# Recurrent, attention, Fourier and feed-forward layers over 256 tokens

A Trainium2 kernel in Tile, and a series of changes to it. Each change is traced through the code, then its result is given.

The kernel carries 256 tokens, as two tiles of 128 rows, through a mixer with recurrent and attention branches, feed-forward layers, attention over a context and a Fourier mixing step. Weight units arrive by DMA in a three-slot "w" ring, are split into high and low float32r parts by ScalarE and VectorE, and each product is three TensorE matmuls in `mm3`. The PSUM banks are divided into three "ps", four "acc" and one "bg", and SBUF tiles share slots by tag. `outer_c` accumulates its pieces in the four "acc" banks and finishes token tile 0 first, so that `after(0)` can run beside the remaining matmuls of token tile 1. Order comes from the tracked reads and writes of each tile: a tile gets its slot at its first write, once every access of the slot's earlier tile has ended.

## The inputs

The reference program's inputs, by name, type and shape:

~~~text
x: float32 [1, 256, 1024]
p: float32 [2, 1, 256, 256]
ffn1_norm: float32 [2, 1024]
ffn1_w_in: float32 [2, 1024, 5632]
ffn1_w_out: float32 [2, 2816, 1024]
mix_norm: float32 [2, 1024]
w_in: float32 [2, 1024, 7176]
merge_b: float32 [2, 2048]
conv_w: float32 [2, 4, 1024]
conv_b: float32 [2, 1024]
rg_wa: float32 [2, 16, 64, 64]
rg_ba: float32 [2, 1024]
rg_wx: float32 [2, 16, 64, 64]
rg_bx: float32 [2, 1024]
rg_lambda: float32 [2, 1024]
f_b: float32 [2, 8]
q_norm: float32 [2, 128]
k_norm: float32 [2, 128]
w_rnn_out: float32 [2, 1024, 1024]
w_attn_out: float32 [2, 1024, 1024]
w_o: float32 [2, 1024, 1024]
ffn2_norm: float32 [2, 1024]
ffn2_w_in: float32 [2, 1024, 5632]
ffn2_w_out: float32 [2, 2816, 1024]
ple_norm: float32 [2, 1024]
ple_w_gate: float32 [2, 1024, 1024]
ple_b_gate: float32 [2, 1024]
ple_w_proj: float32 [2, 256, 1024]
final_norm: float32 [1024]
c_2: float32 [1, 1024]
ctx_2: float32 [1, 256, 1024]
c_ctx_2: float32 [1024]
mod_w_2: float32 [2, 1024, 6144]
mod_b_2: float32 [2, 6144]
norm_g_2: float32 [2, 4, 1024]
attn_w_in_2: float32 [1, 1024, 2048]
attn_w_out_2: float32 [1, 1024, 1024]
q_norm_g_2: float32 [1, 128]
k_norm_g_2: float32 [1, 128]
sink_2: float32 [1, 4]
fourier_w_out_2: float32 [1, 1024, 1024]
ffn_w_up_2: float32 [2, 1024, 5632]
ffn_conv_w_2: float32 [2, 3, 5632]
ffn_conv_b_2: float32 [2, 5632]
ffn_w_down_2: float32 [2, 2816, 1024]
~~~

## The kernel

This version passes the check below. Parts that the changes do not touch are left out, as marked.

~~~python
import math
from contextlib import ExitStack
import numpy as np
import concourse.bass as bass
import concourse.tile as tile
from concourse import mybir
from concourse.masks import make_identity
F32 = mybir.dt.float32
F32R = mybir.dt.float32r
I32 = mybir.dt.int32
AF = mybir.ActivationFunctionType
ALU = mybir.AluOpType
PSUM = bass.MemoryType.PSUM
P = 128
S = 256
D = 1024
DFF = 2816
NH = 8
HD = 128
CTX = 256
EPS = 1e-6
BIG = 3.0e38
N_UNITS = 610
N_MOD_UNITS = 224
ROWS = ["ffn1_norm", "mix_norm", "ffn2_norm", "ple_norm", "ple_b_gate"]
ROW_FINAL = 10
SLOTS = {"a": 22, "r": 9, "y": 8, "g": 4, "t": 4, "row": 4, "bg": 3, "xn": 4}
BANKS = {"ps": 3, "acc": 4, "bg": 1}
UNIT = 1024
N_W, N_SPLIT = 3, 5
TAIL = 4
C_MB, C_CW, C_CB, C_BA, C_BX, C_LAM, C_FB, C_QG, C_KG = 0, 16, 48, 56, 64, 72, 80, 81, 82
C_L1 = 83
C_FCW, C_FCB = 2 * C_L1, 2 * C_L1 + 132
C_L2 = 176
C_C = 2 * C_L1 + 2 * C_L2
C_CC = C_C + 8
N_COLS = C_CC + 8
class Kernel:
    def __init__(self, tc, A, out):
        self.tc, self.nc, self.A, self.out = tc, tc.nc, A, out
        self.specs, self.mod_specs = [], []
        self.uid = 0
    def nm(self, s):
        self.uid += 1
        return f"{s}_{self.uid}"
    def t(self, tag, shape, dt=F32, bufs=1):
        return self.pool.tile(shape, dt, tag=tag, name=self.nm(tag), bufs=bufs)
    def m2(self, tag, dt=F32):
        return self.t(tag, [P, 512], dt, SLOTS[tag])
    def sm(self, n, dt=F32):
        return self.t("sm" + self.stream, [P, 16], dt, 16)[:, :n]
    def ps(self, tag="ps"):
        return self.psp.tile([P, 512], F32, tag=tag, name=self.nm(tag), bufs=BANKS[tag])
    def raw_unit(self, spec):
        i = len(self.specs)
        self.specs.append(spec)
        w = self.t("w", [P, UNIT], F32, N_W)
        self.nc.sync.dma_start(w, self.A["W"][i])
        return w
    def split(self, w):
        wh = self.t("wh", [P, UNIT], F32R, N_SPLIT)
        self.nc.scalar.copy(wh, w)
        wl = self.t("wl", [P, UNIT], F32R, N_SPLIT)
        self.nc.vector.tensor_tensor(wl, w, wh.bitcast(F32), ALU.subtract)
        return wh, wl
    def unit(self, name, layer, r0, nk, c0, ncol):
        wh, wl = self.split(self.raw_unit((name, layer, r0, nk, c0, ncol)))
        return (
            wh.rearrange("p (k c) -> p k c", k=nk),
            wl.rearrange("p (k c) -> p k c", k=nk),
        )
    def units_a(self, name, layer, c0):
        return [self.unit(name, layer, 256 * j, 2, c0, 512) for j in range(4)]
    def units_b(self, name, layer, c0):
        return [self.unit(name, layer, 0, 8, c0 + P * j, P) for j in range(2)]
    def unit_c(self, name, layer, kc):
        wh, wl = self.unit(name, layer, P * kc, 1, 0, D)
        return wh[:, 0], wl[:, 0]
    def mm3(self, ps, ah, al, bh, bl, start, stop):
        mm = self.nc.tensor.matmul
        mm(ps, ah, bh, start=start, stop=False)
        mm(ps, ah, bl, start=False, stop=False)
        mm(ps, al, bh, start=False, stop=stop)
    def group_a(self, xT, t, us):
        xh, xl = xT
        ps = self.ps()
        tk = slice(t * P, t * P + P)
        for kc in range(8):
            wh, wl = us[kc // 2]
            self.mm3(ps, xh[:, kc, tk], xl[:, kc, tk], wh[:, kc % 2], wl[:, kc % 2], kc == 0, kc == 7)
        return ps
    def group_a2(self, xT, us):
        xh, xl = xT
        ps = [self.ps(), self.ps()]
        for kc in range(8):
            wh, wl = us[kc // 2]
            for t in range(2):
                tk = slice(t * P, t * P + P)
                self.mm3(ps[t], xh[:, kc, tk], xl[:, kc, tk], wh[:, kc % 2], wl[:, kc % 2], kc == 0, kc == 7)
        return ps
    def group_b(self, xT, u):
        ps = self.ps()
        for j in range(2):
            wh, wl = u[j]
            for kc in range(8):
                xh, xl = xT(kc)
                self.mm3(ps[:, j * S : j * S + S], wh[:, kc], wl[:, kc], xh, xl, kc == 0, kc == 7)
        return ps
    def outer_c(self, name, layer, pieces, after, tail=TAIL):
        n = len(pieces)
        acc = [[self.ps("acc"), self.ps("acc")] for _ in range(2)]
        us = {}
        def step(kc, t):
            if kc not in us:
                us[kc] = self.unit_c(name, layer, kc)
            wh, wl = us[kc]
            ph, pl = pieces[kc]
            tk = slice(t * P, t * P + P)
            for hf in range(2):
                c = slice(hf * 512, hf * 512 + 512)
                self.mm3(acc[t][hf], ph[:, tk], pl[:, tk], wh[:, c], wl[:, c],
                         kc == 0, kc == n - 1)
        tail = min(tail, n)
        for kc in range(n - tail):
            step(kc, 0)
            step(kc, 1)
        for t in range(2):
            for kc in range(n - tail, n):
                step(kc, t)
            after(t, acc[t])
    def hi_lo(self, src, hi, lo, eng=None):
        self.nc.scalar.copy(hi, src)
        (eng or self.nc.vector).tensor_tensor(lo, src, hi.bitcast(F32), ALU.subtract)
    def rsqrt(self, v, n):
        nc = self.nc
        i, y, vm, t = self.sm(n, I32), self.sm(n), self.sm(n), self.sm(n)
        nc.vector.tensor_scalar(i, v.bitcast(I32), 1, None, ALU.logical_shift_right)
        nc.vector.tensor_scalar(y.bitcast(I32), i, -1, 0x5F3759DF, ALU.mult, ALU.add)
        nc.vector.tensor_scalar(vm, v, -0.5, None, ALU.mult)
        for _ in range(3):
            if n == 1:
                nc.vector.scalar_tensor_tensor(t, y, y, vm, ALU.mult, ALU.mult)
            else:
                nc.vector.tensor_tensor(t, y, y, ALU.mult)
                nc.vector.tensor_tensor(t, t, vm, ALU.mult)
            nc.vector.scalar_tensor_tensor(y, t, 1.5, y, ALU.add, ALU.mult)
        return y
    def rstd2(self, halves, junk):
        nc = self.nc
        s, v = self.sm(2), self.sm(1)
        for j in range(2):
            nc.scalar.activation(junk[j], halves[j], AF.Square, accum_out=s[:, j : j + 1])
        nc.vector.tensor_tensor(v, s[:, 0:1], s[:, 1:2], ALU.add)
        nc.vector.tensor_scalar(v, v, 1.0 / D, EPS, ALU.mult, ALU.add)
        return self.rsqrt(v, 1)
    def head_rstd(self, ps, nh):
        nc = self.nc
        s, v = self.sm(nh), self.sm(nh)
        for h in range(nh):
            junk = self.t("jk", [P, HD], F32, 2)
            nc.scalar.activation(junk, ps[:, h * HD : h * HD + HD], AF.Square, accum_out=s[:, h : h + 1])
        nc.vector.tensor_scalar(v, s, 1.0 / HD, EPS, ALU.mult, ALU.add)
        return self.rsqrt(v, nh)
    def row(self, src, tag="row"):
        r = [self.m2(tag), self.m2(tag)]
        for j in range(2):
            self.nc.sync.dma_start(r[j], src[:, j * 512 : j * 512 + 512].to_broadcast([P, 512]))
        return r
    def prow(self, name, layer):
        k = ROW_FINAL if layer is None else 2 * ROWS.index(name) + layer
        return self.row(self.A["rows"][k : k + 1, :])
    def normed(self, x, g, sh=None):
        nc = self.nc
        xn = [self.m2("xn"), self.m2("xn")]
        r = self.rstd2(x, xn)
        for j in range(2):
            nc.vector.scalar_tensor_tensor(xn[j], x[j], r, g[j], ALU.mult, ALU.mult)
            if sh is not None:
                nc.vector.tensor_tensor(xn[j], xn[j], sh[j], ALU.add)
        return xn
    def transpose4(self, src, tag="ps"):
        ps = self.ps(tag)
        for c in range(4):
            self.nc.tensor.transpose(ps[:, c * P : c * P + P], src[:, c * P : c * P + P], self.ident)
        return ps
    def to_xT(self, xn, xT, t):
        for j in range(2):
            ps = self.transpose4(xn[j])
            o = (slice(None), slice(4 * j, 4 * j + 4), slice(t * P, t * P + P))
            self.hi_lo(ps.rearrange("p (k c) -> p k c", k=4), xT[0][o], xT[1][o])
    def new_xT(self):
        return [self.t(f"xT{i}", [P, 8, S], F32R, 1) for i in range(2)]
    def norm_T(self, g, sh=None):
        xT = self.new_xT()
        def tile_(t):
            self.to_xT(self.normed(self.x[t], g, sh), xT, t)
        return xT, tile_
    def add_scaled(self, f):
        def up(t, acc):
            for hf in range(2):
                x = self.x[t][hf]
                self.nc.vector.scalar_tensor_tensor(x, acc[hf], f, x, ALU.mult, ALU.add)
        return up
    def ffn_up(self, name, layer, xT, act, nxt=lambda: None):
        nc = self.nc
        pieces = {}
        ug = self.units_a(name, layer, 0)
        uu = self.units_a(name, layer, DFF)
        sides = []
        for us in (ug, uu):
            pT = [self.ps("acc"), self.ps("acc")]
            pair = self.group_a2(xT, us) if us is uu else None
# ... lines 214 to 228 left out
        return [pieces[c] for c in range(22)]
    def parts(self, h, tag, eng=None):
        hi, lo = self.m2(tag, F32R), self.m2(tag, F32R)
        self.hi_lo(h, hi, lo, eng)
        return [(hi[:, j * S : j * S + S], lo[:, j * S : j * S + S]) for j in range(2)]
    def swiglu(self, g, u, c):
        nc = self.nc
        s = self.m2("r")
        nc.scalar.activation(s, g, AF.Silu)
        h = self.m2("r")
        nc.vector.tensor_tensor(h, s, u, ALU.mult)
        return self.parts(h, "a", nc.gpsimd)
    def col(self, k, n=1):
        return self.cols[:, k : k + n]
    def softplus_neg(self, lam):
# ... lines 244 to 253 left out
        return lp
    def log1p_half(self, out, e, mk):
        nc = self.nc
        n = e.shape[1]
        z, z2, q = mk(n), mk(n), mk(n)
        k = e.shape[0]
        z, z2, q = z[:k], z2[:k], q[:k]
        nc.vector.tensor_scalar(z, e, 2.0, None, ALU.add)
        nc.vector.reciprocal(z, z)
        nc.vector.tensor_tensor(z, z, e, ALU.mult)
        nc.vector.tensor_tensor(z2, z, z, ALU.mult)
        nc.vector.tensor_scalar(q, z2, 1.0 / 17, None, ALU.mult)
        for d in (15, 13, 11, 9, 7, 5, 3):
            nc.vector.scalar_tensor_tensor(q, q, 1.0 / d, z2, ALU.add, ALU.mult)
        nc.vector.scalar_tensor_tensor(out, q, 1.0, z, ALU.add, ALU.mult)
    def decay(self, layer, xT):
        nc = self.nc
        base = C_L1 * layer
        w = self.raw_unit(("f", layer))
        wh, wl = self.split(w)
        ps = self.ps("bg")
        for kc in range(8):
            c = slice(kc * P, kc * P + P)
            self.mm3(ps[:, :S], wh[:, c], wl[:, c], xT[0][:, kc], xT[1][:, kc], kc == 0, kc == 7)
        mk = lambda n: self.m2("r")[:8, :n]
        f, na, e, lp = mk(S), mk(S), mk(S), mk(S)
        nc.scalar.activation(f, ps[:8, :S], AF.Identity, bias=self.cols[:8, base + C_FB : base + C_FB + 1])
        nc.vector.scalar_tensor_tensor(na, f, -1.0, f, ALU.mult, ALU.min)
        nc.scalar.activation(e, na, AF.Exp)
        self.log1p_half(lp, e, mk)
        nc.vector.tensor_scalar(f, f, 0.0, None, ALU.min)
        nc.vector.scalar_tensor_tensor(f, lp, -2.0, f, ALU.mult, ALU.add)
        d = mk(S)
        nc.vector.tensor_tensor_scan(d, self.ones[:8, :], f, 0.0, ALU.mult, ALU.add)
        ds = self.dsc.tile([8, S], F32, tag="dsc", name=self.nm("dsc"))
        nc.sync.dma_start(ds, d)
        dk = []
        for j in range(4):
            m = self.m2("y")
            nc.sync.dma_start(
                m, ds[2 * j : 2 * j + 2, :].rearrange("(o h) s -> o (h s)", o=1).to_broadcast([P, 512]))
            dk.append(m.rearrange("p (h s) -> p h s", h=2))
        pd = self.ps("bg")
        for t in range(2):
            nc.tensor.transpose(pd[:, t * 8 : t * 8 + 8], d[:, t * P : t * P + P], self.ident[:8, :8])
        dq = self.sm(16)
        nc.vector.tensor_copy(dq, pd[:, :16])
        d0 = []
        for j in range(2):
            m = self.m2("y").rearrange("p (h s) -> p h s", h=4)
            for jj in range(2):
                q = dq[:, 4 * j + 2 * jj : 4 * j + 2 * jj + 2]
                nc.vector.tensor_tensor(m[:, 2 * jj : 2 * jj + 2], dk[2 * j + jj][:, :, :P],
                                        q.rearrange("p (h o) -> p h o", o=1).to_broadcast([P, 2, P]),
                                        ALU.subtract)
            nc.gpsimd.affine_select(m, m, [[0, 4], [-1, P]], ALU.is_ge, BIG, base=0, channel_multiplier=1)
            d0.append(m)
        for j in range(4):
# ... lines 312 to 317 left out
    def heads_T(self, src, scale=None):
        nc = self.nc
        ps = self.transpose4(src, "acc")
        o = self.m2("a")
        if scale is None:
            nc.scalar.copy(o, ps)
        else:
            nc.scalar.activation(o, ps, AF.Copy, scale=scale)
        return o
    def mixer(self, layer, xT, after):
# ... lines 328 to 330 left out
        R, A_ = 2048, 5120
# ... lines 332 to 335 left out
        for which, c0 in ((0, R), (1, R + 1024), (2, R + 2048)):
            for g in range(2):
                us = self.units_a(name, layer, c0 + 512 * g)
                pair = self.group_a2(xT, us) if which or g else None
                for t in range(2):
                    ps = pair[t] if pair else self.group_a(xT, t, us)
                    if which == 2:
                        o = self.m2("a")
                        nc.scalar.copy(o, ps)
                        v[2 * g + t] = o
                        continue
                    self.stream = "q"
                    o = self.m2("t")
                    r = self.head_rstd(ps, 4)
                    nc.vector.tensor_tensor(
                        o.rearrange("p (h d) -> p h d", h=4), ps.rearrange("p (h d) -> p h d", h=4),
                        r.rearrange("p (h o) -> p h o", o=1).to_broadcast([P, 4, HD]), ALU.mult)
                    qk[which][2 * g + t] = self.heads_T(o, self.qkg[layer] if which == 0 else None)
            if which == 0:
                mask = self.decay(layer, xT)
        yT, oT, gates = [], [], []
        for b in range(2):
            self.stream = "r"
            st = self.recurrent(layer, xf, b, gates)
            self.stream = "a"
            for hp in (2 * b, 2 * b + 1):
                oT += self.attend_pair(hp, qk, v, mask)
            yT += self.recurrent_end(st)
        mT, sigs = [], []
        def merge_gates(i):
            sig = []
            for w in range(2):
                ps = self.group_b(xf, self.units_b(name, layer, A_ + 8 + 1024 * w + 256 * i))
                m = self.m2("g")
                for j in range(2):
                    sl = slice(j * S, j * S + S)
                    k = base + C_MB + 8 * w + 2 * i + j
                    nc.scalar.activation(m[:, sl], ps[:, sl], AF.Tanh, scale=0.5, bias=self.colh[:, k : k + 1])
                sig.append(m)
            sigs.append(sig)
        merge_gates(0)
        merge_gates(1)
        for i in range(4):
            sig = sigs[i]
            pa = self.group_b(lambda kc: yT[kc], self.units_b("w_rnn_out", layer, 256 * i))
            nc.vector.scalar_tensor_tensor(sig[0], sig[0], 1.0, pa, ALU.add, ALU.mult)
            pb = self.group_b(lambda kc: oT[kc], self.units_b("w_attn_out", layer, 256 * i))
            nc.vector.scalar_tensor_tensor(sig[1], sig[1], 1.0, pb, ALU.add, ALU.mult)
            nc.vector.tensor_tensor(sig[0], sig[0], sig[1], ALU.add)
            mT += self.parts(sig[0], "a")
            if i < 2:
                merge_gates(i + 2)
        self.stream = "n"
        self.outer_c("w_o", layer, mT, after)
    def recurrent(self, layer, xf, b, gates):
        nc = self.nc
        base = C_L1 * layer
        rxc, thr, thi, tv, rg = [], [], [], [], []
        for i in (2 * b, 2 * b + 1):
            ps = self.group_b(xf, self.units_b("w_in", layer, 256 * i))
            m = self.m2("r")
            for j in range(2):
                c = 2 * i + j
                p_, o = ps[:, j * S : j * S + S], m[:, j * S : j * S + S]
                cw = lambda k: self.col(base + C_CW + 8 * k + c)
                nc.scalar.activation(o, p_, AF.Identity, scale=cw(3), bias=self.col(base + C_CB + c))
                for k in range(1, 4):
                    nc.vector.scalar_tensor_tensor(o[:, k:], p_[:, : S - k], cw(3 - k), o[:, k:],
                                                   ALU.mult, ALU.add)
            rxc.append(m)
        for gi, (lst, cb) in enumerate(((thr, C_BA), (thi, C_BX))):
            w = self.t("gate", [P, 512], F32, 1)
            nc.sync.dma_start(w, self.A["gates"][layer, gi, b])
            for i in range(2):
                ps = self.ps("bg")
                m = self.m2("r")
                for j in range(2):
                    c = 4 * b + 2 * i + j
                    sl = slice(j * S, j * S + S)
                    nc.tensor.matmul(ps[:, sl], w[:, (2 * i + j) * P : (2 * i + j + 1) * P], rxc[i][:, sl],
                                     start=True, stop=True)
                    nc.scalar.activation(m[:, sl], ps[:, sl], AF.Tanh, scale=0.5,
                                         bias=self.colh[:, base + cb + c : base + cb + c + 1])
                lst.append(m)
        for i in range(2):
            tt, ee = self.m2("r"), thr[i]
            for j in range(2):
                c = 8 * layer + 4 * b + 2 * i + j
                sl = slice(j * S, j * S + S)
                p2, n4 = self.sp2[:, c : c + 1], self.sp4n[:, c : c + 1]
                nc.scalar.activation(tt[:, sl], thr[i][:, sl], AF.Tanh, scale=p2, bias=p2)
                nc.scalar.activation(ee[:, sl], thr[i][:, sl], AF.Exp, scale=n4, bias=n4)
            nc.vector.scalar_tensor_tensor(rxc[i], thi[i], 1.0, rxc[i], ALU.add, ALU.mult)
            nc.vector.scalar_tensor_tensor(rxc[i], ee, 1.0, rxc[i], ALU.add, ALU.mult)
            nc.vector.scalar_tensor_tensor(thi[i], ee, 1.0, tt, ALU.add, ALU.mult)
            nc.vector.tensor_scalar(thi[i], thi[i], -1.0, 1.0, ALU.mult, ALU.add)
            tv.append(tt)
        for i in range(2):
            ps = self.group_b(xf, self.units_b("w_in", layer, 1024 + 512 * b + 256 * i))
            m = self.m2("r")
            nc.scalar.copy(m, ps)
            rg.append(m)
        return rxc, thi, tv, rg
    def recurrent_end(self, st):
        nc = self.nc
        rxc, a, tv, rg = st
        for m in tv:
            nc.scalar.activation(m, m, AF.Sqrt)
        for m in rg:
            nc.scalar.activation(m, m, AF.Gelu_apprx_tanh)
        out = []
        for i in range(2):
            nc.vector.tensor_tensor(rxc[i], rxc[i], tv[i], ALU.mult)
            for j in range(2):
                sl = slice(j * S, j * S + S)
                nc.vector.tensor_tensor_scan(tv[i][:, sl], a[i][:, sl], rxc[i][:, sl], 0.0, ALU.mult, ALU.add)
            nc.vector.scalar_tensor_tensor(rg[i], tv[i], 0.5, rg[i], ALU.mult, ALU.mult)
            out += self.parts(rg[i], "y", nc.gpsimd)
        return out
    def attend_pair(self, hp, qk, v, mask):
        nc = self.nc
        po = self.ps("acc")
        for hh in range(2):
            h = 2 * hp + hh
            hs = slice((h % 4) * HD, (h % 4) * HD + HD)
            g = 2 * (h // 4)
            pT = self.ps("acc")
            for t in range(2):
                ps = self.ps("acc")
                for kt in range(t + 1):
                    nc.tensor.matmul(ps[:, kt * P : kt * P + P], qk[0][g + t][:, hs], qk[1][g + kt][:, hs],
                                     start=True, stop=True)
                e = self.softmax(ps[:, : (t + 1) * P], mask[t][h])
                for kt in range(t + 1):
                    nc.tensor.transpose(pT[:, (t + kt) * P : (t + kt) * P + P], e[:, kt * P : kt * P + P], self.ident)
            pv = self.m2("t")
            nc.scalar.copy(pv[:, : 3 * P], pT[:, : 3 * P])
            o = po[:, hh * S : hh * S + S]
            nc.tensor.matmul(o[:, :P], v[g][:, hs], pv[:, :P], start=True, stop=True)
            nc.tensor.matmul(o[:, P:], v[g][:, hs], pv[:, P : 2 * P], start=True, stop=False)
            nc.tensor.matmul(o[:, P:], v[g + 1][:, hs], pv[:, 2 * P : 3 * P], start=False, stop=True)
        return self.parts(po, "a")
    def softmax(self, ps, mask, init=-BIG):
# ... lines 479 to 485 left out
        else:
            nc.vector.tensor_tensor_reduce(e, ps, mask, 1.0, init, ALU.subtract, ALU.max, m)
            nc.vector.tensor_scalar(nm, m, -1.0, None, ALU.mult)
            nc.scalar.activation(e, e, AF.Exp, bias=nm, accum_out=s)
        if not isinstance(init, float):
            es = self.sm(1)
            nc.scalar.activation(es, init, AF.Exp, bias=nm)
            nc.vector.tensor_tensor(s, s, es, ALU.add)
        r = self.sm(1)
        nc.vector.reciprocal(r, s)
        nc.vector.tensor_scalar(e, e, r, None, ALU.mult)
        return e
    def ple_begin(self, layer):
        nc = self.nc
        pt = self.m2("g")
        nc.sync.dma_start(pt, self.A["pT"][layer])
        pp = self.parts(pt, "g")
        us = [self.unit_c("ple_w_proj", layer, k) for k in range(2)]
        res = []
        for t in range(2):
            tk = slice(t * P, t * P + P)
            for hf in range(2):
                c = slice(hf * 512, hf * 512 + 512)
                ps = self.ps("bg")
                for k in range(2):
                    self.mm3(ps, pp[k][0][:, tk], pp[k][1][:, tk], us[k][0][:, c], us[k][1][:, c], k == 0, k == 1)
                o = self.m2("y")
                nc.scalar.copy(o, ps)
                res.append(o)
        return res
    def ple(self, layer, xT, brow, after):
        nc = self.nc
        pp = self.ple_begin(layer)
        for g in range(2):
            us = self.units_a("ple_w_gate", layer, 512 * g)
            for t in range(2):
                ps = self.group_a(xT, t, us)
                th = self.m2("r")
                nc.vector.tensor_tensor(th, ps, brow[g], ALU.add)
                nc.scalar.activation(th, th, AF.Tanh, scale=0.5)
                nc.vector.scalar_tensor_tensor(th, th, 1.0, pp[2 * t + g], ALU.add, ALU.mult)
                x = self.x[t][g]
                nc.vector.scalar_tensor_tensor(x, th, 0.5, x, ALU.mult, ALU.add)
                if g == 1:
                    after(t)
    def mods_group(self, layer, g, sc, dst):
        nc = self.nc
        acc = self.m2("bg")
        for q in range(8):
            i = len(self.mod_specs)
            self.mod_specs.append((layer, q, g))
            w = self.t("wm", [P, 512], F32, 2)
            nc.sync.dma_start(w, self.A["M"][i])
            o = acc if q == 0 else w
            nc.gpsimd.tensor_tensor(o, w, sc[:, q : q + 1].to_broadcast([P, 512]), ALU.mult)
            if q:
                nc.gpsimd.tensor_tensor(acc, acc, w, ALU.add)
        ah, al = self.m2("bg", F32R), self.m2("bg", F32R)
        self.hi_lo(acc, ah, al, nc.gpsimd)
        ps = self.ps("bg")
        nc.tensor.matmul(ps, self.ones_r, ah, start=True, stop=False)
        nc.tensor.matmul(ps, self.ones_r, al, start=False, stop=True)
        o = acc[0:1, :]
        nc.scalar.copy(o, ps[0:1, :])
        nc.sync.dma_start(dst, o)
    def mods_rows(self, layer, raw, n, ctx):
        nc = self.nc
        m = self.t("mm", [P, 48], F32, 1)
        b = self.t("mb", [P, 48], F32, 1)
        g = self.t("mg", [P, 32], F32, 1)
        nc.sync.dma_start(m[:, : 8 * n].rearrange("p (r j) -> p r j", j=8),
                          raw.rearrange("r (p j) -> p r j", p=P)[:, :n])
        nc.sync.dma_start(b.rearrange("p (r j) -> p r j", j=8),
                          self.A["mod_b"][layer].rearrange("(r p j) -> p r j", p=P, j=8))
        nc.sync.dma_start(g.rearrange("p (r j) -> p r j", j=8),
                          self.A["norm_g"][layer].rearrange("r (p j) -> p r j", p=P))
        nc.vector.tensor_tensor(m[:, : 8 * n], m[:, : 8 * n], b[:, : 8 * n], ALU.add)
        sl = lambda k: slice(8 * k, 8 * k + 8)
        todo = [(1, 0, True)] + ([] if n == 2 else [(2, 1, False), (4, 2, True), (5, 3, False)])
        for k, gk, one in todo:
            if one:
                nc.vector.scalar_tensor_tensor(m[:, sl(k)], m[:, sl(k)], 1.0, g[:, sl(gk)], ALU.add, ALU.mult)
            else:
                nc.vector.tensor_tensor(m[:, sl(k)], m[:, sl(k)], g[:, sl(gk)], ALU.mult)
        fin = self.dsc.tile([n, D], F32, tag=f"fin{layer}{ctx}", name=self.nm("fin"))
        nc.sync.dma_start(fin.rearrange("r (p j) -> p r j", p=P), m[:, : 8 * n].rearrange("p (r j) -> p r j", j=8))
        return fin
    def mods_plan(self):
        for key, layer, n, sc in (("c", 0, 6, self.sc), ("x", 0, 2, self.scc), ("d", 1, 6, self.sc)):
            raw = self.dsc.tile([n, D], F32, tag=f"raw{key}", name=self.nm("raw"))
            for g in range(2 * n):
                self.mods_group(layer, g, sc, raw[g // 2 : g // 2 + 1, (g % 2) * 512 : (g % 2) * 512 + 512])
                yield
            self.fin[key] = self.mods_rows(layer, raw, n, key)
            yield
    def mrow(self, key, k):
        return self.row(self.fin[key][k : k + 1, :], "y")
    def add_normed(self, g):
        nc = self.nc
        def up(t, acc):
            tmp = [self.m2("xn"), self.m2("xn")]
            r = self.rstd2(acc, tmp)
            for hf in range(2):
                nc.vector.scalar_tensor_tensor(tmp[hf], acc[hf], r, g[hf], ALU.mult, ALU.mult)
                x = self.x[t][hf]
                nc.vector.tensor_tensor(x, x, tmp[hf], ALU.add)
        return up
    def rope_tables(self):
        nc = self.nc
# ... lines 595 to 626 left out
    def ctx_T(self):
# ... lines 628 to 639 left out
        return hc
    def group_ctx(self, hc, t, us):
        ps = self.ps()
        for kc in range(8):
            wh, wl = us[kc // 2]
            hi, lo = hc[t][kc // 4]
            self.mm3(ps, hi[:, kc % 4], lo[:, kc % 4], wh[:, kc % 2], wl[:, kc % 2], kc == 0, kc == 7)
        return ps
    def attention2(self, hc, xT, after, norm_tiles):
# ... lines 649 to 720 left out
        for g in range(2):
            for hp in range(2):
                po = self.ps("acc")
                for hh in range(2):
                    h = 2 * hp + hh
                    for t in range(2):
                        ps = self.ps("acc")
                        nc.tensor.matmul(ps, qT[g][t][:, h * HD : h * HD + HD], kT[g][hp], start=True, stop=True)
                        if g == 0:
                            e = self.softmax(ps, None)
                        else:
                            e = self.softmax(ps, bmask[t], sink[:, h : h + 1])
                        pT = self.ps("acc")
                        for c in range(4):
                            nc.tensor.transpose(pT[:, c * P : c * P + P], e[:, c * P : c * P + P], self.ident)
                        pv = self.m2("t")
                        nc.scalar.copy(pv, pT)
                        o = po[:, hh * S + t * P : hh * S + t * P + P]
                        for c in range(4):
                            nc.tensor.matmul(o, vt[g][c][:, hp * HD : hp * HD + HD], pv[:, c * P : c * P + P],
                                             start=c == 0, stop=c == 3)
                oT += self.parts(po, "a")
        self.outer_c("attn_w_out", 0, oT, after)
    def fourier(self, rows, after):
        nc = self.nc
        g, sh = rows
        dft = []
        for t in range(2):
            a = self.m2("t")
            nc.sync.dma_start(a, self.A["dft"][t * P : t * P + P, :512])
            b = self.m2("t")
            nc.sync.dma_start(b[:, :256], self.A["dft"][t * P : t * P + P, 512:])
            ah, al, bh, bl = (self.m2("r", F32R) for _ in range(4))
            self.hi_lo(a, ah, al)
            self.hi_lo(b[:, :256], bh[:, :256], bl[:, :256])
            dft.append((ah, al, bh, bl))
        hp = []
        def tile_(t):
            xn = self.normed(self.x[t], g, sh)
            hs = []
            for j in range(2):
                hi, lo = self.m2("a", F32R), self.m2("a", F32R)
                self.hi_lo(xn[j], hi, lo)
                hs.append((hi, lo))
            hp.append(hs)
        def rest():
            fT = []
            uv = []
            for c in range(8):
                ps = self.ps()
                cc = slice((c % 4) * P, (c % 4) * P + P)
                for t in range(2):
                    hi, lo = hp[t][c // 4]
                    self.mm3(ps, hi[:, cc], lo[:, cc], dft[t][0], dft[t][1], t == 0, t == 1)
                uv.append(self.parts(ps, "a"))
            for grp in range(4):
                ps = self.ps()
                for dc in range(2):
                    o = ps[:, dc * S : dc * S + S]
                    cc = slice(dc * P, dc * P + P)
                    for k in range(2):
                        (uh, ul), (vh, vl) = uv[2 * grp + k]
                        ch, cl, sh_, sl_ = dft[k]
                        self.mm3(o, ch[:, cc], cl[:, cc], uh, ul, k == 0, False)
                        self.mm3(o, sh_[:, cc], sl_[:, cc], vh, vl, False, k == 1)
                fT += self.parts(ps, "a")
            self.outer_c("fourier_w_out", 0, fT, after)
        return tile_, rest
    def convglu(self, layer):
        nc = self.nc
        base = C_L2 * layer
        def act(g, u, c):
            res = []
            for side, ps in ((0, g), (22, u)):
                m = self.m2("r")
                for j in range(2):
                    k = side + c + j
                    p_, o = ps[:, j * S : j * S + S], m[:, j * S : j * S + S]
                    cw = lambda i: self.col(base + C_FCW + 44 * i + k)
                    nc.scalar.activation(o, p_, AF.Identity, scale=cw(1), bias=self.col(base + C_FCB + k))
                    nc.vector.scalar_tensor_tensor(o[:, 1:], p_[:, : S - 1], cw(0), o[:, 1:], ALU.mult, ALU.add)
                    nc.vector.scalar_tensor_tensor(o[:, : S - 1], p_[:, 1:], cw(2), o[:, : S - 1], ALU.mult, ALU.add)
                res.append(m)
            s, h = res
            nc.scalar.activation(s, s, AF.Silu)
            nc.vector.tensor_tensor(h, h, s, ALU.mult)
            return self.parts(h, "a", nc.gpsimd)
        return act
    def setup(self, ctx):
        nc, tc = self.nc, self.tc
        self.stream = "n"
        self.pool = ctx.enter_context(tc.tile_pool(name="sb", bufs=1))
        self.psp = ctx.enter_context(tc.tile_pool(name="pp", bufs=1, space=PSUM))
        self.dsc = ctx.enter_context(tc.tile_pool(name="dr", bufs=1, space=bass.MemoryType.DRAM))
        self.x = []
        for t in range(2):
            xt = [self.t(f"x{t}{j}", [P, 512]) for j in range(2)]
            for j in range(2):
                nc.sync.dma_start(xt[j], self.A["x"][t * P : t * P + P, j * 512 : j * 512 + 512])
            self.x.append(xt)
        self.ident = self.t("ident", [P, P])
        make_identity(nc, self.ident)
        self.cols = self.t("cols", [P, N_COLS])
        nc.sync.dma_start(self.cols, self.A["cols"])
        self.ones = self.t("ones", [P, S])
        nc.gpsimd.memset(self.ones, 1.0)
        self.ones_r = self.t("onesr", [P, P], F32R)
        nc.scalar.copy(self.ones_r, self.ones[:, :P])
        self.colh = self.t("colh", [P, 2 * C_L1])
        nc.vector.tensor_scalar(self.colh, self.cols[:, : 2 * C_L1], 0.5, None, ALU.mult)
        self.qkg = []
        self.sp2 = self.t("sp2", [P, 16])
        self.sp4n = self.t("sp4n", [P, 16])
        for i in range(2):
            b = C_L1 * i
            q = self.t(f"qkg{i}", [P, 1])
            nc.vector.scalar_tensor_tensor(q, self.col(b + C_QG), HD ** -0.5, self.col(b + C_KG), ALU.mult, ALU.mult)
            self.qkg.append(q)
            sp = self.softplus_neg(self.col(b + C_LAM, 8))
            nc.vector.tensor_scalar(self.sp2[:, 8 * i : 8 * i + 8], sp, 2.0, None, ALU.mult)
            nc.vector.tensor_scalar(self.sp4n[:, 8 * i : 8 * i + 8], sp, -4.0, None, ALU.mult)
        self.sc = self.t("sc", [P, 8])
        self.scc = self.t("scc", [P, 8])
        nc.scalar.activation(self.sc, self.col(C_C, 8), AF.Silu)
        nc.scalar.activation(self.scc, self.col(C_CC, 8), AF.Silu)
        self.fin = {}
    def build(self):
        nc = self.nc
        with ExitStack() as ctx:
            self.setup(ctx)
            mods = self.mods_plan()
            def bg(n):
                for _ in range(n):
                    next(mods, None)
            def then(up, tile_):
                def f(t, acc):
                    up(t, acc)
                    tile_(t)
                return f
# ... lines 860 to 863 left out
            for i in range(2):
# ... lines 865 to 880 left out
                else:
                    bg(1000)
                    hc = self.ctx_T()
                    fr = self.prow(None, None)
                    def last(t):
                        y = self.normed(self.x[t], fr)
                        for j in range(2):
                            nc.vector.tensor_copy(self.x[t][j], y[j])
                    self.ple(i, xT, brow, last)
            xT, nt = self.norm_T(self.mrow("c", 1), self.mrow("c", 0))
            g1 = self.mrow("c", 2)
            up = self.add_normed(g1)
            rows2 = {}
            nx = {}
            def begin(key, k):
                nx[key, k] = self.norm_T(self.mrow(key, k + 1), self.mrow(key, k))
            begin2 = self.norm_T(self.mrow("c", 4), self.mrow("c", 3))
            self.attention2(hc, xT, then(up, begin2[1]), nt)
            h = self.ffn_up("ffn_w_up", 0, begin2[0], self.convglu(0))
            up = self.add_normed(self.mrow("c", 5))
            ft, rest = self.fourier((self.mrow("d", 1), self.mrow("d", 0)),
                                    lambda t, acc: fin1(t, acc))
            self.outer_c("ffn_w_down", 0, h, then(up, ft))
            up1 = self.add_normed(self.mrow("d", 2))
            xT, nt = self.norm_T(self.mrow("d", 4), self.mrow("d", 3))
            fin1 = then(up1, nt)
            rest()
            h = self.ffn_up("ffn_w_up", 1, xT, self.convglu(1))
            up = self.add_normed(self.mrow("d", 5))
            def store(t):
                for j in range(2):
                    nc.sync.dma_start(self.out[t * P : t * P + P, j * 512 : j * 512 + 512], self.x[t][j])
            self.outer_c("ffn_w_down", 1, h, then(up, store))
        assert len(self.specs) == N_UNITS, len(self.specs)
        assert len(self.mod_specs) == N_MOD_UNITS, len(self.mod_specs)
WEIGHTS_2 = {
    "attn_w_in": "attn_w_in_2", "attn_w_out": "attn_w_out_2", "fourier_w_out": "fourier_w_out_2",
    "ffn_w_up": "ffn_w_up_2", "ffn_w_down": "ffn_w_down_2",
}
def lay_units(inp, specs):
    W = np.zeros((len(specs), P, UNIT), np.float32)
    for i, sp in enumerate(specs):
        if sp[0] == "f":
            w = inp["w_in"][sp[1]][:, 5120:5128].reshape(8, P, 8).transpose(1, 0, 2)
            W[i].reshape(P, 8, P)[:, :, :8] = w
        else:
            name, layer, r0, nk, c0, ncol = sp
            a = inp[WEIGHTS_2.get(name, name)][layer]
            W[i] = a[r0 : r0 + nk * P, c0 : c0 + ncol].reshape(nk, P, ncol).transpose(1, 0, 2).reshape(P, UNIT)
    return W
def lay_gates(inp):
    G = np.zeros((2, 2, 8, P, P), np.float32)
    for k, nme in enumerate(("rg_wa", "rg_wx")):
        for b in range(16):
            r = (b % 2) * 64
            G[:, k, b // 2, r : r + 64, r : r + 64] = inp[nme][:, b]
    return G.reshape(2, 2, 2, 4, P, P).transpose(0, 1, 2, 4, 3, 5).reshape(2, 2, 2, P, 512)
def lay_mods(inp, specs):
    M = np.empty((len(specs), P, 512), np.float32)
    for i, (layer, q, g) in enumerate(specs):
        M[i] = inp["mod_w_2"][layer][P * q : P * q + P, 512 * g : 512 * g + 512]
    return M
def lay_cols(inp):
    def pack(a):
        return np.asarray(a, np.float32).reshape(-1, P).T
# ... lines 946 to 970 left out
def lay(inputs, k):
    inp = {n: np.asarray(v) for n, v in inputs.items()}
    dft, rope = shape_constants()
    rows = [inp[n] for n in ROWS] + [inp["final_norm"][None]]
    return {
        "W": lay_units(inp, k.specs), "M": lay_mods(inp, k.mod_specs), "gates": lay_gates(inp), "cols": lay_cols(inp),
        "rows": np.concatenate(rows, 0), "x": inp["x"][0], "ctx": inp["ctx_2"][0],
        "pT": inp["p"][:, 0].transpose(0, 2, 1).reshape(2, 2, P, S).transpose(0, 2, 1, 3).reshape(2, P, 512),
        "mod_b": inp["mod_b_2"], "norm_g": inp["norm_g_2"], "q_norm_g": inp["q_norm_g_2"],
        "k_norm_g": inp["k_norm_g_2"], "sink": inp["sink_2"], "dft": dft, "rope": rope,
    }
SHAPES = {
# ... lines 983 to 986 left out
def program():
    import concourse.bacc as bacc
    nc = bacc.Bacc("TRN2", target_bir_lowering=False, num_devices=1)
    A = {n: nc.dram_tensor(f"in_{n}", s, F32, kind="ExternalInput").ap() for n, s in SHAPES.items()}
    out = nc.dram_tensor("out_0", (S, D), F32, kind="ExternalOutput").ap()
    with tile.TileContext(nc) as tc:
        k = Kernel(tc, A, out)
        k.build()
    return nc, k
def kernel(**inputs):
    from concourse.bass_utils import run_bass_kernel_spmd
    nc, k = program()
    arrays = {f"in_{n}": np.ascontiguousarray(a) for n, a in lay(inputs, k).items()}
    r = run_bass_kernel_spmd(nc, [arrays], core_ids=[0])
    return r.results[0]["out_0"].reshape(1, S, D)
~~~

## The check

Each version is built for the chip and then run in the instruction-level simulator with its race detector on. The run must end, and the outputs must be finite and agree with the reference within bounds. A version can fail by a data race (a PSUM bank conflict among them), a semaphore race, a deadlock, NaN or inf, wrong values, a read of memory that it has not written, or a refusal by the build. The simulator fills memory that was never written with NaN and refuses most reads of bytes that still belong to an earlier tile. Tile gives a tile its slot at its first write; tiles of one tag take their slots in the order in which the code first writes them, while other ready work may be reordered; a deadlock over slots is found when the kernel is built.

## Change 1, to the kernel above

~~~diff
--- before.py
+++ after.py
@@ -24,7 +24,7 @@
 N_MOD_UNITS = 224
 ROWS = ["ffn1_norm", "mix_norm", "ffn2_norm", "ple_norm", "ple_b_gate"]
 ROW_FINAL = 10
-SLOTS = {"a": 22, "r": 9, "y": 8, "g": 4, "t": 4, "row": 4, "bg": 3, "xn": 4}
+SLOTS = {"a": 22, "r": 9, "y": 8, "g": 4, "t": 4, "row": 4, "bg": 2, "bg2": 2, "xn": 4}
 BANKS = {"ps": 3, "acc": 4, "bg": 1}
 UNIT = 1024
 N_W, N_SPLIT = 3, 5
@@ -49,7 +49,7 @@
     def m2(self, tag, dt=F32):
         return self.t(tag, [P, 512], dt, SLOTS[tag])
     def sm(self, n, dt=F32):
-        return self.t("sm" + self.stream, [P, 16], dt, 16)[:, :n]
+        return self.t("sm" + self.stream, [P, 16], dt, 12)[:, :n]
     def ps(self, tag="ps"):
         return self.psp.tile([P, 512], F32, tag=tag, name=self.nm(tag), bufs=BANKS[tag])
     def raw_unit(self, spec):
@@ -186,7 +186,7 @@
         return ps
     def to_xT(self, xn, xT, t):
         for j in range(2):
-            ps = self.transpose4(xn[j])
+            ps = self.transpose4(xn[j], "acc")
             o = (slice(None), slice(4 * j, 4 * j + 4), slice(t * P, t * P + P))
             self.hi_lo(ps.rearrange("p (k c) -> p k c", k=4), xT[0][o], xT[1][o])
     def new_xT(self):
@@ -283,8 +283,9 @@
         self.log1p_half(lp, e, mk)
         nc.vector.tensor_scalar(f, f, 0.0, None, ALU.min)
         nc.vector.scalar_tensor_tensor(f, lp, -2.0, f, ALU.mult, ALU.add)
-        d = mk(S)
-        nc.vector.tensor_tensor_scan(d, self.ones[:8, :], f, 0.0, ALU.mult, ALU.add)
+        d, one = mk(S), mk(S)
+        nc.gpsimd.memset(one, 1.0)
+        nc.vector.tensor_tensor_scan(d, one, f, 0.0, ALU.mult, ALU.add)
         ds = self.dsc.tile([8, S], F32, tag="dsc", name=self.nm("dsc"))
         nc.sync.dma_start(ds, d)
         dk = []
@@ -528,7 +529,7 @@
                 nc.vector.scalar_tensor_tensor(x, th, 0.5, x, ALU.mult, ALU.add)
                 if g == 1:
                     after(t)
-    def mods_group(self, layer, g, sc, dst):
+    def mods_group(self, layer, g, sc):
         nc = self.nc
         acc = self.m2("bg")
         for q in range(8):
@@ -540,12 +541,15 @@
             nc.gpsimd.tensor_tensor(o, w, sc[:, q : q + 1].to_broadcast([P, 512]), ALU.mult)
             if q:
                 nc.gpsimd.tensor_tensor(acc, acc, w, ALU.add)
-        ah, al = self.m2("bg", F32R), self.m2("bg", F32R)
+        return acc
+    def mods_sum(self, acc, dst):
+        nc = self.nc
+        ah, al = self.m2("bg2", F32R), self.m2("bg2", F32R)
         self.hi_lo(acc, ah, al, nc.gpsimd)
         ps = self.ps("bg")
         nc.tensor.matmul(ps, self.ones_r, ah, start=True, stop=False)
         nc.tensor.matmul(ps, self.ones_r, al, start=False, stop=True)
-        o = acc[0:1, :]
+        o = self.t("gate", [P, 512], F32, 1)[0:1, :]
         nc.scalar.copy(o, ps[0:1, :])
         nc.sync.dma_start(dst, o)
     def mods_rows(self, layer, raw, n, ctx):
@@ -573,8 +577,14 @@
     def mods_plan(self):
         for key, layer, n, sc in (("c", 0, 6, self.sc), ("x", 0, 2, self.scc), ("d", 1, 6, self.sc)):
             raw = self.dsc.tile([n, D], F32, tag=f"raw{key}", name=self.nm("raw"))
-            for g in range(2 * n):
-                self.mods_group(layer, g, sc, raw[g // 2 : g // 2 + 1, (g % 2) * 512 : (g % 2) * 512 + 512])
+            last = None
+            for g in range(2 * n + 1):
+                if g < 2 * n:
+                    acc = self.mods_group(layer, g, sc)
+                if last is not None:
+                    k = g - 1
+                    self.mods_sum(last, raw[k // 2 : k // 2 + 1, (k % 2) * 512 : (k % 2) * 512 + 512])
+                last = acc
                 yield
             self.fin[key] = self.mods_rows(layer, raw, n, key)
             yield
@@ -822,10 +832,10 @@
         make_identity(nc, self.ident)
         self.cols = self.t("cols", [P, N_COLS])
         nc.sync.dma_start(self.cols, self.A["cols"])
-        self.ones = self.t("ones", [P, S])
-        nc.gpsimd.memset(self.ones, 1.0)
+        one = self.m2("t")[:, :P]
+        nc.gpsimd.memset(one, 1.0)
         self.ones_r = self.t("onesr", [P, P], F32R)
-        nc.scalar.copy(self.ones_r, self.ones[:, :P])
+        nc.scalar.copy(self.ones_r, one)
         self.colh = self.t("colh", [P, 2 * C_L1])
         nc.vector.tensor_scalar(self.colh, self.cols[:, : 2 * C_L1], 0.5, None, ALU.mult)
         self.qkg = []
~~~

The change pipelines `mods_group` with a new `mods_sum`, resizes the "bg" and "sm" rings, moves the `to_xT` transposes to "acc" banks, and replaces `self.ones` with short-lived tiles. Two things are to be checked: whether each transpose in `to_xT` gets an "acc" bank while `outer_c` holds its accumulators, and whether two "bg" slots cover the running `acc` and the `last` still to be summed.

`outer_c` opens four "acc" tiles on four banks. The printed calls pass 8 or 22 pieces against `TAIL = 4`, so `acc[1]` is written before `after(t, acc[t])` first runs, and every bank is taken. `up` reads both halves of `acc[0]`, and `to_xT` transposes an `xn` computed from the `x` that `up` writes. Its two transposes therefore find the two banks of `acc[0]` already read, and they need nothing from `acc[1]`.

Each trip of `mods_plan` but the last fills one `acc`, and from the second trip on `mods_sum` reads `last` in the two operations of `hi_lo`. The output row lies in "gate", so `last` ends there, before the next trip writes its `acc`: two live tiles, two slots. Trip `2 * n` sums group `2 * n - 1`, so every group is sent.

The "bg" and "bg2" rings together gain one 2 KiB slot. Dropping `ones` returns 1 KiB, and four fewer 64-byte slots in each of the three streams that call `sm` return 768 bytes, so the pool grows by only 256 bytes. A norm takes two "sm" tiles in `rstd2` and four in `rsqrt`, six of twelve. `decay` with `log1p_half` takes nine "r" tiles for nine slots. The "gate" slot passes in code order between the DMA of `mods_sum` and the four matmuls of each `gi` trip in `recurrent`.

Verdict: it passes the check.

Result: the version passed the check.

## Change 2, to the kernel above

~~~diff
--- before.py
+++ after.py
@@ -362,7 +362,7 @@
                 oT += self.attend_pair(hp, qk, v, mask)
             yT += self.recurrent_end(st)
         mT, sigs = [], []
-        def merge_gates(i):
+        for i in range(4):
             sig = []
             for w in range(2):
                 ps = self.group_b(xf, self.units_b(name, layer, A_ + 8 + 1024 * w + 256 * i))
@@ -373,8 +373,6 @@
                     nc.scalar.activation(m[:, sl], ps[:, sl], AF.Tanh, scale=0.5, bias=self.colh[:, k : k + 1])
                 sig.append(m)
             sigs.append(sig)
-        merge_gates(0)
-        merge_gates(1)
         for i in range(4):
             sig = sigs[i]
             pa = self.group_b(lambda kc: yT[kc], self.units_b("w_rnn_out", layer, 256 * i))
@@ -383,8 +381,6 @@
             nc.vector.scalar_tensor_tensor(sig[1], sig[1], 1.0, pb, ALU.add, ALU.mult)
             nc.vector.tensor_tensor(sig[0], sig[0], sig[1], ALU.add)
             mT += self.parts(sig[0], "a")
-            if i < 2:
-                merge_gates(i + 2)
         self.stream = "n"
         self.outer_c("w_o", layer, mT, after)
     def recurrent(self, layer, xf, b, gates):
~~~

The change computes all four pairs of merge gates in `mixer` before the loop that consumes them, instead of two ahead and two inside that loop. Two things are to be checked: whether the four "g" slots can serve the eight `m` tiles written before the first `sig` is consumed, and whether `pa` can get its "ps" bank after the gate groups that precede it.

Each gate tile `m = self.m2("g")` is first written by the `AF.Tanh` activation that reads the group's "ps" bank. Four trips of `i` and two of `w` write eight such tiles, and "g" has four slots. The first four are `sigs[0]` and `sigs[1]`, whose readers all stand in the second loop, from the `scalar_tensor_tensor` lines to `mT += self.parts(sig[0], "a")`. The fifth Tanh has no slot until the first trip of that loop releases one.

That trip begins with `pa = self.group_b(...)`, which needs one of three "ps" banks, granted in code order after all eight gate groups. Gate groups five, six and seven finish their matmuls and hold the three banks, because their only readers are the Tanh activations that wait for "g". Group eight waits for a bank, and `pa` stands behind it.

The circle is closed: `pa` needs a bank, the bank needs the fifth Tanh, that Tanh needs a "g" slot, and the slot needs `pa`. No order of issue can break it.

Verdict: it deadlocks.

Result: the version deadlocked.

~~~text
DeadlockException: Deadlock detected!
Tile row_1441_7564 (needed by I-7566, InstDMACopy from kernel.py::168) is waiting for a slot of tag 'row' of pool 'sb' (bufs=4); all of that tag's slots are held by row_1347_7080, row_1348_7081, row_415_2278, row_416_2279.
Tile gate_2107_10892 (needed by I-10893, InstDMACopy from kernel.py::404) is waiting for a slot of tag 'gate' of pool 'sb' (bufs=1); all of that tag's slots are held by gate_2102_10878.
Tile g_891_4398 (needed by I-4399, InstActivation from kernel.py::373) is waiting for a slot of tag 'g' of pool 'sb' (bufs=4); all of that tag's slots are held by g_859_4142, g_867_4206, g_875_4270, g_883_4334.
[cut]
~~~

## Change 3, to the kernel above

~~~diff
--- before.py
+++ after.py
@@ -283,8 +283,9 @@
         self.log1p_half(lp, e, mk)
         nc.vector.tensor_scalar(f, f, 0.0, None, ALU.min)
         nc.vector.scalar_tensor_tensor(f, lp, -2.0, f, ALU.mult, ALU.add)
-        d = mk(S)
-        nc.vector.tensor_tensor_scan(d, self.ones[:8, :], f, 0.0, ALU.mult, ALU.add)
+        d, one = mk(S), mk(S)
+        nc.gpsimd.memset(one, 1.0)
+        nc.vector.tensor_tensor_scan(d, one, f, 0.0, ALU.mult, ALU.add)
         ds = self.dsc.tile([8, S], F32, tag="dsc", name=self.nm("dsc"))
         nc.sync.dma_start(ds, d)
         dk = []
@@ -545,7 +546,7 @@
         ps = self.ps("bg")
         nc.tensor.matmul(ps, self.ones_r, ah, start=True, stop=False)
         nc.tensor.matmul(ps, self.ones_r, al, start=False, stop=True)
-        o = acc[0:1, :]
+        o = self.t("gate", [P, 512], F32, 1)[0:1, :]
         nc.scalar.copy(o, ps[0:1, :])
         nc.sync.dma_start(dst, o)
     def mods_rows(self, layer, raw, n, ctx):
@@ -822,10 +823,10 @@
         make_identity(nc, self.ident)
         self.cols = self.t("cols", [P, N_COLS])
         nc.sync.dma_start(self.cols, self.A["cols"])
-        self.ones = self.t("ones", [P, S])
-        nc.gpsimd.memset(self.ones, 1.0)
+        one = self.m2("t")[:, :P]
+        nc.gpsimd.memset(one, 1.0)
         self.ones_r = self.t("onesr", [P, P], F32R)
-        nc.scalar.copy(self.ones_r, self.ones[:, :P])
+        nc.scalar.copy(self.ones_r, one)
         self.colh = self.t("colh", [P, 2 * C_L1])
         nc.vector.tensor_scalar(self.colh, self.cols[:, : 2 * C_L1], 0.5, None, ALU.mult)
         self.qkg = []
~~~

The change drops the persistent `self.ones`, fills a tile of ones in `decay` and another in `setup`, and stages the output row of `mods_group` in a "gate" tile. Two things are to be checked: whether nine "r" slots hold every tile live in `decay` once `one` is added, and whether the single "gate" slot passes between `mods_group` and `recurrent` with each reader finished.

`decay` takes `f`, `na`, `e` and `lp`, `log1p_half` takes `z`, `z2` and `q`, and `d, one = mk(S), mk(S)` adds two: nine "r" tiles for nine slots. The memset fills 8 partitions by 256 columns, exactly what the scan reads, and this tracked read makes VectorE wait for GpSimd. In `setup`, the "t" tile is filled over the 128 columns of the view `one`, read once by `nc.scalar.copy(self.ones_r, one)` and released.

In `mods_group` the "gate" tile is written by `nc.scalar.copy(o, ps[0:1, :])` and read by `nc.sync.dma_start(dst, o)`, with no `yield` between. In `recurrent` it is written by a DMA and read by four matmuls within one `gi` trip. Neither tile is live across the other function's lines. Slots are granted in code order, so for its slot each first write waits only for the DMA or the matmuls of an earlier tile. The single "bg" bank, which both functions also use, passes in the same code order, and each of its tiles is likewise read before the next "bg" tile is written, so slot and bank cannot wait for each other.

Verdict: it passes the check.

Result: the version passed the check.

## Change 4, on top of change 1

~~~diff
--- before.py
+++ after.py
@@ -74,9 +74,12 @@
         return [self.unit(name, layer, 256 * j, 2, c0, 512) for j in range(4)]
     def units_b(self, name, layer, c0):
         return [self.unit(name, layer, 0, 8, c0 + P * j, P) for j in range(2)]
-    def unit_c(self, name, layer, kc):
-        wh, wl = self.unit(name, layer, P * kc, 1, 0, D)
-        return wh[:, 0], wl[:, 0]
+    def unit_c(self, name, layer, kc, tag=None):
+        w = self.raw_unit((name, layer, P * kc, 1, 0, D))
+        if tag is None:
+            wh, wl = self.split(w)
+            return [(wh[:, c : c + 512], wl[:, c : c + 512]) for c in (0, 512)]
+        return [self.hi_lo(w[:, c : c + 512], self.m2(tag, F32R), self.m2(tag, F32R)) for c in (0, 512)]
     def mm3(self, ps, ah, al, bh, bl, start, stop):
         mm = self.nc.tensor.matmul
         mm(ps, ah, bh, start=start, stop=False)
@@ -107,31 +110,31 @@
                 xh, xl = xT(kc)
                 self.mm3(ps[:, j * S : j * S + S], wh[:, kc], wl[:, kc], xh, xl, kc == 0, kc == 7)
         return ps
-    def outer_c(self, name, layer, pieces, after, tail=TAIL):
+    def outer_c(self, name, layer, pieces, after, spare=("r", "r", "t")):
         n = len(pieces)
         acc = [[self.ps("acc"), self.ps("acc")] for _ in range(2)]
-        us = {}
-        def step(kc, t):
-            if kc not in us:
-                us[kc] = self.unit_c(name, layer, kc)
-            wh, wl = us[kc]
-            ph, pl = pieces[kc]
+        tail = min(TAIL + len(spare), n)
+        def step(i, t, w):
+            ph, pl = pieces[i]
             tk = slice(t * P, t * P + P)
             for hf in range(2):
-                c = slice(hf * 512, hf * 512 + 512)
-                self.mm3(acc[t][hf], ph[:, tk], pl[:, tk], wh[:, c], wl[:, c],
-                         kc == 0, kc == n - 1)
-        tail = min(tail, n)
-        for kc in range(n - tail):
-            step(kc, 0)
-            step(kc, 1)
+                self.mm3(acc[t][hf], ph[:, tk], pl[:, tk], *w[hf], i == 0, i == n - 1)
+        for i in range(n - tail):
+            w = self.unit_c(name, layer, i)
+            step(i, 0, w)
+            step(i, 1, w)
+        us = {}
         for t in range(2):
-            for kc in range(n - tail, n):
-                step(kc, t)
+            for i in range(n - tail, n):
+                if t == 0:
+                    k = i - (n - tail) - TAIL
+                    us[i] = self.unit_c(name, layer, i, spare[k] if k >= 0 else None)
+                step(i, t, us[i])
             after(t, acc[t])
     def hi_lo(self, src, hi, lo, eng=None):
         self.nc.scalar.copy(hi, src)
         (eng or self.nc.vector).tensor_tensor(lo, src, hi.bitcast(F32), ALU.subtract)
+        return hi, lo
     def rsqrt(self, v, n):
         nc = self.nc
         i, y, vm, t = self.sm(n, I32), self.sm(n), self.sm(n), self.sm(n)
@@ -506,10 +509,9 @@
         for t in range(2):
             tk = slice(t * P, t * P + P)
             for hf in range(2):
-                c = slice(hf * 512, hf * 512 + 512)
                 ps = self.ps("bg")
                 for k in range(2):
-                    self.mm3(ps, pp[k][0][:, tk], pp[k][1][:, tk], us[k][0][:, c], us[k][1][:, c], k == 0, k == 1)
+                    self.mm3(ps, pp[k][0][:, tk], pp[k][1][:, tk], *us[k][hf], k == 0, k == 1)
                 o = self.m2("y")
                 nc.scalar.copy(o, ps)
                 res.append(o)
@@ -750,7 +752,7 @@
                             nc.tensor.matmul(o, vt[g][c][:, hp * HD : hp * HD + HD], pv[:, c * P : c * P + P],
                                              start=c == 0, stop=c == 3)
                 oT += self.parts(po, "a")
-        self.outer_c("attn_w_out", 0, oT, after)
+        self.outer_c("attn_w_out", 0, oT, after, ("r", "r", "t", "g"))
     def fourier(self, rows, after):
         nc = self.nc
         g, sh = rows
@@ -776,13 +778,15 @@
         def rest():
             fT = []
             uv = []
-            for c in range(8):
-                ps = self.ps()
-                cc = slice((c % 4) * P, (c % 4) * P + P)
+            for c0 in (0, 3, 6):
+                chunks = range(c0, min(c0 + 3, 8))
+                ps = {c: self.ps() for c in chunks}
                 for t in range(2):
-                    hi, lo = hp[t][c // 4]
-                    self.mm3(ps, hi[:, cc], lo[:, cc], dft[t][0], dft[t][1], t == 0, t == 1)
-                uv.append(self.parts(ps, "a"))
+                    for c in chunks:
+                        cc = slice((c % 4) * P, (c % 4) * P + P)
+                        hi, lo = hp[t][c // 4]
+                        self.mm3(ps[c], hi[:, cc], lo[:, cc], dft[t][0], dft[t][1], t == 0, t == 1)
+                uv += [self.parts(ps[c], "a") for c in chunks]
             for grp in range(4):
                 ps = self.ps()
                 for dc in range(2):
@@ -794,7 +798,7 @@
                         self.mm3(o, ch[:, cc], cl[:, cc], uh, ul, k == 0, False)
                         self.mm3(o, sh_[:, cc], sl_[:, cc], vh, vl, False, k == 1)
                 fT += self.parts(ps, "a")
-            self.outer_c("fourier_w_out", 0, fT, after)
+            self.outer_c("fourier_w_out", 0, fT, after, ("t", "g"))
         return tile_, rest
     def convglu(self, layer):
         nc = self.nc
@@ -910,7 +914,7 @@
             up = self.add_normed(self.mrow("c", 5))
             ft, rest = self.fourier((self.mrow("d", 1), self.mrow("d", 0)),
                                     lambda t, acc: fin1(t, acc))
-            self.outer_c("ffn_w_down", 0, h, then(up, ft))
+            self.outer_c("ffn_w_down", 0, h, then(up, ft), ("t", "g"))
             up1 = self.add_normed(self.mrow("d", 2))
             xT, nt = self.norm_T(self.mrow("d", 4), self.mrow("d", 3))
             fin1 = then(up1, nt)
@@ -920,7 +924,7 @@
             def store(t):
                 for j in range(2):
                     nc.sync.dma_start(self.out[t * P : t * P + P, j * 512 : j * 512 + 512], self.x[t][j])
-            self.outer_c("ffn_w_down", 1, h, then(up, store))
+            self.outer_c("ffn_w_down", 1, h, then(up, store), ("r", "r", "t", "g"))
         assert len(self.specs) == N_UNITS, len(self.specs)
         assert len(self.mod_specs) == N_MOD_UNITS, len(self.mod_specs)
 WEIGHTS_2 = {
~~~

The change lengthens the tail of `outer_c`, keeps the extra weight units in tiles of the `spare` tags, and interleaves chunks over three "ps" banks in `rest`. Two things are to be checked: whether every `outer_c` call finds enough free slots in its `spare` tags, and whether the "acc" banks rotate correctly in `attn_w_out`, where `acc[1]` is first written after `after(0)`.

A spare unit takes four `[P, 512]` tiles, so the longest list asks for eight of nine "r" slots, four of four "t" and four of four "g". Layer 0 of `ffn_w_down` runs while eight `dft` tiles in "r" await `rest`; its list is `("t", "g")`, and `a` and `b` leave "t" once `hi_lo` has split them. Its six tail pieces keep 6 of 22 "a" slots, so `tile_` finds its four. At the other printed calls the lines before have read their "r", "t" and "g" tiles, and `up` and `tile_` ask for none.

In `attn_w_out`, `tail = min(4 + 4, 8)`, so the first loop has no trips. `acc[0]` takes two "acc" banks, the transposes of `after(0)` two more, and `acc[1]` follows into banks that `up` or `hi_lo` has read.

In `rest`, three chunks use three "ps" banks. The Trainium skill's page "PSUM — Partial Sum Buffer" confines a start's clearing to its own bank, so interleaving is harmless. `hp` and `uv` need at most 20 of 22 "a" slots.

Verdict: it passes the check.

Result: the version passed the check.

## Change 5, on top of change 4

~~~diff
--- before.py
+++ after.py
@@ -752,7 +752,7 @@
                             nc.tensor.matmul(o, vt[g][c][:, hp * HD : hp * HD + HD], pv[:, c * P : c * P + P],
                                              start=c == 0, stop=c == 3)
                 oT += self.parts(po, "a")
-        self.outer_c("attn_w_out", 0, oT, after, ("r", "r", "t", "g"))
+        self.outer_c("attn_w_out", 0, oT, after)
     def fourier(self, rows, after):
         nc = self.nc
         g, sh = rows
@@ -778,15 +778,13 @@
         def rest():
             fT = []
             uv = []
-            for c0 in (0, 3, 6):
-                chunks = range(c0, min(c0 + 3, 8))
-                ps = {c: self.ps() for c in chunks}
+            for c in range(8):
+                ps = self.ps()
+                cc = slice((c % 4) * P, (c % 4) * P + P)
                 for t in range(2):
-                    for c in chunks:
-                        cc = slice((c % 4) * P, (c % 4) * P + P)
-                        hi, lo = hp[t][c // 4]
-                        self.mm3(ps[c], hi[:, cc], lo[:, cc], dft[t][0], dft[t][1], t == 0, t == 1)
-                uv += [self.parts(ps[c], "a") for c in chunks]
+                    hi, lo = hp[t][c // 4]
+                    self.mm3(ps, hi[:, cc], lo[:, cc], dft[t][0], dft[t][1], t == 0, t == 1)
+                uv.append(self.parts(ps, "a"))
             for grp in range(4):
                 ps = self.ps()
                 for dc in range(2):
~~~

The change gives `attn_w_out` the default `spare` tags and returns the first loop of `rest` to one chunk and one "ps" bank at a time. Two things are to be checked: whether the 22 "a" slots hold the `hp` tiles still to be read beside the growing `uv`, and whether `attn_w_out` finds eight "r" and four "t" slots free for its tail.

`hp` holds 2 × 2 × 2 = 8 "a" tiles, and each chunk adds two to `uv`. Chunks 0 to 3 read `hp[t][0]`, so through chunk 3 there are at most 8 + 8 = 16 tiles, and then four of the `hp` tiles have met their last reader. Chunks 4 to 7 bring the total to at most 4 + 16 = 20 of 22. In the `grp` loop each trip has read four `uv` tiles before its `parts` takes two. A chunk's "ps" bank is read by the two operations of `parts` and returns.

`attn_w_out` has 8 pieces and a tail of 4 + 3 = 7. Unit 0 serves both token tiles, units 1 to 4 keep four of five "wh" and "wl" slots, units 5 and 6 take eight "r" tiles, and unit 7 four "t". Every `pv` is read by matmuls before the call, which is the function's last line and gets no tiles except through `oT` and `after`. `then(up, begin2[1])` uses "xn", "sm" and rows in "y", and its transposes take the "acc" banks that `up` has read. No held "r" or "t" slot is asked for.

Verdict: it passes the check.

Result: the version passed the check.

## Change 6, on top of change 4

~~~diff
--- before.py
+++ after.py
@@ -914,7 +914,7 @@
             up = self.add_normed(self.mrow("c", 5))
             ft, rest = self.fourier((self.mrow("d", 1), self.mrow("d", 0)),
                                     lambda t, acc: fin1(t, acc))
-            self.outer_c("ffn_w_down", 0, h, then(up, ft), ("t", "g"))
+            self.outer_c("ffn_w_down", 0, h, then(up, ft))
             up1 = self.add_normed(self.mrow("d", 2))
             xT, nt = self.norm_T(self.mrow("d", 4), self.mrow("d", 3))
             fin1 = then(up1, nt)
@@ -924,7 +924,7 @@
             def store(t):
                 for j in range(2):
                     nc.sync.dma_start(self.out[t * P : t * P + P, j * 512 : j * 512 + 512], self.x[t][j])
-            self.outer_c("ffn_w_down", 1, h, then(up, store), ("r", "r", "t", "g"))
+            self.outer_c("ffn_w_down", 1, h, then(up, store))
         assert len(self.specs) == N_UNITS, len(self.specs)
         assert len(self.mod_specs) == N_MOD_UNITS, len(self.mod_specs)
 WEIGHTS_2 = {
~~~

The change makes both `ffn_w_down` calls use the default `spare` tags, "r", "r" and "t", in place of their own lists. Two things are to be checked: whether the first call can obtain eight "r" slots while the `dft` tiles await `rest`, and whether the second call finds its "r" and "t" slots released by earlier readers.

`self.fourier(...)` is called before the first `ffn_w_down` and splits `dft` into 2 × 4 = 8 "r" tiles. Their readers are the matmuls in `rest`, called after that `outer_c`. One of nine "r" slots remains. With 22 pieces and a tail of 4 + 3 = 7, units 15 to 18 use `split`, and unit 19 asks for four "r" tiles. Its first `hi` takes the ninth slot; the `lo` that `hi_lo` writes beside it by `tensor_tensor` has none.

Step 19 for token tile 0 needs that `lo`, so `acc[0]` cannot reach its stop at piece 21 and `after(0, acc[0])` cannot read a finished sum. `after` runs `ft`, which writes `hp`, and every chunk matmul of `rest` reads `hp`. So `lo` waits for a `dft` release, the release waits for `rest`, `rest` waits for `hp`, and `hp` waits for `lo`.

The second call stands after `rest()`, and `convglu` ends its "r" tiles in `parts`, so eight "r" and four "t" slots would be free there. The circle at the first call closes before it.

Verdict: it deadlocks.

Result: the version deadlocked.

~~~text
DeadlockException: Deadlock detected!
Tile y_3850_19332 (needed by I-19334, InstDMACopy from kernel.py::171) is waiting for a slot of tag 'y' of pool 'sb' (bufs=8); all of that tag's slots are held by y_3714_18764, y_3715_18765, y_3716_18768, y_3717_18769, y_3718_18772, y_3719_18773, y_3848_19328, y_3849_19329.
Tile r_3795_19125 (needed by I-19127, InstTensorTensor from kernel.py::136) is waiting for a slot of tag 'r' of pool 'sb' (bufs=9); all of that tag's slots are held by r_3722_18780, r_3723_18781, r_3724_18782, r_3725_18783, r_3728_18792, r_3729_18793, r_3730_18794, r_3731_18795, r_3794_19124.
Tile w_3914_19634 (needed by I-19635, InstDMACopy from kernel.py::59) is waiting for a slot of tag 'w' of pool 'sb' (bufs=3); all of that tag's slots are held by w_3793_19122, w_3798_19138, w_3911_19622.
[cut]
~~~
